# A change to a kernel

A Trainium2 kernel in raw Bass. Each change is traced through the code before it is run; then its result is given, and at the end why.

## The inputs

From the reference program:

~~~python
D_MODEL = 1024
BATCH = 1
SEQ = 512
DEPTH = 2
RMS_EPS = 1e-6
ROPE_THETA = 500000.0
HEAD_DIM = 64
ROPE_DIMS = HEAD_DIM // 4
Q_BLOCK = 128
NEG_INF = -1e30
MLSTM_HEADS = 4
MLSTM_HEAD_DIM = D_MODEL // 2 // MLSTM_HEADS
MLSTM_W = MLSTM_HEADS * MLSTM_HEAD_DIM
MLSTM_CHUNK = 64
CONV_WIDTH = 4
DIFF_HEADS = 4
DIFF_HEAD_DIM = D_MODEL // 2 // DIFF_HEADS // 2
DIFF_W = DIFF_HEADS * 2 * DIFF_HEAD_DIM
NSA_HEADS = D_MODEL // HEAD_DIM
NSA_KV_HEADS = 4
NSA_HEAD_DIM = HEAD_DIM
NSA_Q_W = NSA_HEADS * NSA_HEAD_DIM
NSA_KV_W = NSA_KV_HEADS * NSA_HEAD_DIM
CMP_BLOCK = 32
CMP_STRIDE = 16
CMP_HIDDEN = 256
SEL_BLOCK = 64
N_SEL = 6
N_LOCAL = 2
WINDOW = 256
NSA_Q_BLOCK = 32
FORCE_SCORE = 1e4
FFN_HIDDEN = -(-8 * D_MODEL // (3 * 256)) * 256
EVEN_SPLITS = (2 * MLSTM_W, MLSTM_W, MLSTM_W, MLSTM_HEADS, MLSTM_HEADS, DIFF_W, DIFF_W, DIFF_W)
ODD_SPLITS = (NSA_Q_W,) + (NSA_KV_W,) * 6 + (3 * NSA_HEADS,)
kernel_name = "hybrid_mlstm_diffattn_nsa_swiglu"
~~~

The reference program's inputs, by name, type and shape:

~~~text
x: float32 [1, 512, 1024]
l0_mix_norm: float32 [1024]
l0_w_in: float32 [1024, 3592]
l0_conv_w: float32 [4, 1024]
l0_b_igate: float32 [4]
l0_b_fgate: float32 [4]
l0_mlstm_norm: float32 [4, 128]
l0_lam_q1: float32 [64]
l0_lam_k1: float32 [64]
l0_lam_q2: float32 [64]
l0_lam_k2: float32 [64]
l0_diff_norm: float32 [4, 128]
l0_w_out: float32 [1024, 1024]
l0_ffn_norm: float32 [1024]
l0_w_gate: float32 [1024, 2816]
l0_w_up: float32 [1024, 2816]
l0_w_down: float32 [2816, 1024]
l1_mix_norm: float32 [1024]
l1_w_in: float32 [1024, 2608]
l1_cmp_pos_k: float32 [32, 64]
l1_cmp_w1_k: float32 [2048, 256]
l1_cmp_w2_k: float32 [256, 64]
l1_cmp_pos_v: float32 [32, 64]
l1_cmp_w1_v: float32 [2048, 256]
l1_cmp_w2_v: float32 [256, 64]
l1_b_gate: float32 [16, 3]
l1_w_out: float32 [1024, 1024]
l1_ffn_norm: float32 [1024]
l1_w_gate: float32 [1024, 2816]
l1_w_up: float32 [1024, 2816]
l1_w_down: float32 [2816, 1024]
final_norm: float32 [1024]
~~~

## The kernel

This version passes the check below. Parts that the changes do not touch are left out, as marked.

~~~python
from contextlib import ExitStack
import concourse.bass as bass
from concourse import mybir
ALU = mybir.AluOpType
ACT = mybir.ActivationFunctionType
AX = mybir.AxisListType
F32 = mybir.dt.float32
F32R = mybir.dt.float32r
P = 128
D = 1024
T = 512
KT = D // P
# ... lines 13 to 20 left out
NCMP, CPAD = 31, 32
CHUNKS = 16
CCOLS = GROUPS * NCMP
# ... lines 24 to 27 left out
RAW, SPL = 4, 2
# ... lines 29 to 31 left out
K_IDENT, K_ONES, K_ROPEC, K_ROPES, K_CAUSAL, K_WIN = 0, 128, 256, 768, 1280, 1792
K_CADD, K_VIS, K_TRI, K_SEL, K_KLT, K_SA, K_SB, K_HALF, K_END = 2176, 2304, 2336, 2464, 2976, 3040, 3048, 3056, 3088
# ... lines 34 to 89 left out
TILES = ([("X", b) for b in range(8)] + [("PAR", 0)]
# ... lines 91 to 93 left out
         + [("KC", 0), ("KC", 1), ("VC", 0), ("VC", 1), ("KS", 0), ("KS", 1), ("KW", 0), ("KW", 1)]
         + [("Q", m) for m in range(5)] + [("KCD", 0), ("Q", 5), ("Q", 6), ("Q", 7), ("GT", 0)]
         + [("VSW", i) for i in range(4)]
         + [("OC", k) for k in range(8)] + [("OB", k) for k in range(16)]
         + [("WO1", m) for m in range(8)] + [("UP1", t) for t in range(2 * HT)] + [("DN1", m) for m in range(8)])
# ... lines 99 to 104 stand in the diff
    bank, used, nxt, turn = {}, [0] * 8, 0, 0
    for kind, k in TILES:
        if kind in ("DN0", "DN1"):
# ... lines 108 to 134 left out
SWAP = [i + 8 if i < 8 else i - 8 if i < 16 else i for i in range(32)]
# ... lines 136 to 140 left out
def cmp_entries(unit):
    if unit not in CMP_FIRST:
        return range(0)
    return range(CMP_FIRST[unit], min([e for e in CMP_FIRST.values() if e > CMP_FIRST[unit]] + [2 * CHUNKS]))
# ... lines 145 to 175 left out
    before = ROUNDS[k - 1]
# ... lines 177 to 234 left out
def trunk(nc, A, consts, out):
    with ExitStack() as ctx:
# ... lines 237 to 243 left out
        def S(name):
            if name not in sems:
                sems[name] = ctx.enter_context(nc.semaphore(name))
            return sems[name]
        kc = place("shape_constants", K_END)
# ... lines 249 to 253 left out
        rinv = place("rinv", T)
# ... lines 255 to 257 left out
        tmp = [place(f"work{s}", 516) for s in range(4)]
# ... lines 259 to 282 left out
        def row(name, first, rows, dt=F32):
            return place(name, rows * T, dt, arena + 4 * first * T)
        qk = row("qk_m", 0, 8)
        vm = place("v_m", 4 * VMW, F32, arena + 4 * 8 * T)
        so = row("sig_o", 13, 4)
        qd = row("q_d", 17, 4)
        kd = row("k_d", 21, 4)
        vd = row("v_d", 25, 4)
        sn = [row(f"step{s}", 29 + s, 1) for s in range(8)]
        decay = [row("decay0", 13, 3), row("decay1", 29, 3), row("decay2", 25, 4)]
        nmb = row("neg_m_rows", 37, 4)
        pT = [row(f"diff_probs_T{s}", 41 + s, 1) for s in range(2)]
        osb = [place(f"head_rows{s}", P, F32, arena + 4 * (43 * T + s * P)) for s in range(2)]
        osq = place("head_squares", P, F32, arena + 4 * (43 * T + 2 * P))
        mixh = [row("mix_high_m", 4, 4, F32R), row("mix_high_d", 21, 4, F32R)]
# ... lines 298 to 303 stand in the diff
        ipre, fpre = row("i_pre", 41, 1)[0:4, :], row("f_pre", 42, 1)[0:4, :]
        gsum, godd = row("gate_sums", 43, 1)[0:64, :], row("gate_odd", 40, 1)[0:64, :]
        Gh = row("ffn_high", 0, HT, F32R)
        Gl = row("ffn_low", HT, HT, F32R)
        qraw = row("q_raw", 0, 8)
        gpre = row("gate_pre", 31, 1)[0:48, :]
        selm = row("sel_mask", 0, 4)
        tk = row("topk_work", 4, 2)
        qrot = row("q_rot", 8, 8)
        ksd = row("k_sel_dup", 16, 4)
        kwd = row("k_win_dup", 20, 4)
        vsw = row("v_sel_win", 24, 4)
        oacc = row("o_rows", 28, 8)
        kvd = [row("k_cmp_dup", 28, 4), row("v_cmp_dup", 32, 4)]
        kph = row("cmp_in_high", 36, 4, F32R)
        kpl = row("cmp_in_low", 40, 4, F32R)
        sr = [row(f"score{s}", r, 1) for s, r in enumerate((6, 41, 7, 40, 36, 37, 38, 39))]
        eT = [place(f"probs_T{s}", 8 * T, F32, y_at + 4 * 8 * T * s) for s in range(2)]
        osum = [row(f"branch_sums{s}", 42 + s, 1) for s in range(2)]
        vcb = row("vc_blocks", 42, 2)
        vhid = [row(f"v_hidden{s}", 28 + s, 1) for s in range(2)]
# ... lines 325 to 331 left out
        aux = ctx.enter_context(nc.psum_tensor("aux", [P, 4, T], F32))
        ident = kc[:, K_IDENT:K_IDENT + P]
        ones = kc[:, K_ONES:K_ONES + P]
        ropec, ropes = kc[:, K_ROPEC:K_ROPEC + T], kc[:, K_ROPES:K_ROPES + T]
# ... lines 336 to 360 left out
        def ps(tile):
            b = BANK[tile][0]
            return abank[b] if b < ABANKS else aux[:, b - ABANKS, :]
        def col(m, n=P):
            return slice(m * n, (m + 1) * n)
        def tcol(m):
            return slice(m * T, (m + 1) * T)
        def bank_free(tile):
            return S(f"bank_free{BANK[tile][0]}")
        def wait_bank(eng, tile, it=0, per=0):
            n = BANK[tile][1]
            if n:
                eng.wait_ge(bank_free(tile), n + it * per)
        def wait_taken(eng, tile, it=0, per=0):
            eng.wait_ge(bank_free(tile), BANK[tile][1] + 1 + it * per)
# ... lines 376 to 379 left out
        def load(eng, u, view, src, it=0, per=0):
            if u >= RAW:
                eng.wait_ge(S("split_low"), u - RAW + 1 + it * per)
            eng.dma_start(view, src).then_inc(S(f"raw_in{u % RAW}"), 16)
        def if_columns(w, side):
            return w[:, 0:KT * P].rearrange("p (k s g h) -> p k s g h", s=2, g=2, h=32)[:, :, side, :, 0:4]
        def split_high(act, u, it=0, per=0):
# ... lines 387 to 400 left out
            dst, src = wh[u % SPL][:, 0:w], raw[u % RAW][:, 0:w]
            if u == FIRST["IF"]:
                dst, src = if_columns(wh[u % SPL], 0), src.rearrange("p (k g h) -> p k g h", g=2, h=4)
            act.activation(dst, src, ACT.Copy).then_inc(S("split_high"), 1)
        def split_low(dve, u, it=0, per=0):
# ... lines 406 to 408 left out
            if u in HALVED:
# ... lines 410 to 413 left out
                dve.tensor_tensor(wl[u % SPL][:, w // 2:w], raw[u % RAW][:, w // 2:w],
                                  wh[u % SPL][:, w // 2:w].bitcast(F32), ALU.subtract).then_inc(S("split_low"), 1)
                return
            dve.wait_ge(S("split_high"), u + 1 + it * per)
            dst, src, high = wl[u % SPL][:, 0:w], raw[u % RAW][:, 0:w], wh[u % SPL][:, 0:w]
            if u == FIRST["IF"]:
                dst, high = if_columns(wh[u % SPL], 1), if_columns(wh[u % SPL], 0)
                src = src.rearrange("p (k g h) -> p k g h", g=2, h=4)
            dve.tensor_tensor(dst, src, high.bitcast(F32), ALU.subtract).then_inc(S("split_low"), 1)
# ... lines 423 to 432 left out
        def take_probs(eng, t):
# ... lines 434 to 439 left out
            dst = eT[b % 2].rearrange("p (h t) -> p h t", t=T)[:, n % 8:n % 8 + count, 0:w]
            src = turn_bank(("probs", t))[:, 0:count * w].rearrange("p (h t) -> p h t", h=count)
            if on_act(t):
                eng.activation(dst, src, ACT.Copy).then_inc(S("probs_by_act"), 1)
            else:
                eng.tensor_copy(dst, src).then_inc(S("probs_by_dve"), 1)
# ... lines 446 to 449 left out
        def _(sp):
            sp.dma_start(kc[:, 0:256], consts[:, 0:256]).then_inc(S("ident_in"), 16)
# ... lines 452 to 495 left out
            sp.dma_start(kc[:, 256:K_END], consts[:, 256:K_END]).then_inc(S("consts_in"), 16)
# ... lines 497 to 508 left out
        def _(pe):
# ... lines 510 to 530 left out
            def token_unit(u, tiles, j, fresh=False, behind=None):
                s = u % SPL
                unit_split(u)
                for i, tile in enumerate(tiles):
                    if j == 0:
                        wait_bank(pe, tile)
                    for kk in range(2):
# ... lines 538 to 541 left out
                        mm = mm3(ps(tile)[:, :], yh[:, y], yl[:, y], wh[s][:, tcol(kk)], wl[s][:, tcol(kk)],
# ... lines 543 to 549 left out
            def gate_spread(i):
                if i == 0:
                    pe.wait_ge(S("gate_rows"), 7)
                    pe.wait_ge(S("consts_in"), 16)
                    for t in range(TT):
                        pe.transpose(aux[:, 0, 4 * t:4 * t + 4], grow[0:4, 3 * T + t * P:3 * T + (t + 1) * P],
                                     ident[0:4, 0:4])
                        mm = pe.transpose(aux[:, 0, 16 + 4 * t:20 + 4 * t],
# ... lines 558 to 565 stand in the diff
                wait_bank(pe, tile)
                for k in range(KT):
                    both, high = wh[s][:, col(k)], wh[s][:, k * P:k * P + 64]
                    if k:
                        pe.matmul(ps(tile)[0:64, :], high, yl[:, tcol(k)], start=False, stop=False)
                    mm = pe.matmul(ps(tile)[:, :], both, yh[:, tcol(k)], start=(k == 0), stop=(k == KT - 1))
                    if k == 0:
                        pe.matmul(ps(tile)[0:64, :], high, yl[:, tcol(k)], start=False, stop=False)
                mm.then_inc(S("unit_done"), 1)
            def narrow_unit(u, tile, n):
# ... lines 576 to 578 left out
                for k in range(KT):
                    mm = mm3(ps(tile)[0:n, :], wh[s][:, k * n:(k + 1) * n], wl[s][:, k * n:(k + 1) * n],
                             yh[:, tcol(k)], yl[:, tcol(k)], k == 0, k == KT - 1)
# ... lines 582 to 631 left out
            for j in range(3):
                first_products(j, 0)
                features_in(j + 1)
                if j == 1:
                    pe.wait_ge(S("params_in"), 144)
                    wait_bank(pe, ("PAR", 0))
                    pe.transpose(ps(("PAR", 0))[:, 0:PROWS], prow[0:PROWS, 0:P], ident[0:PROWS, 0:PROWS])\
# ... lines 639 to 644 left out
            gate_unit(AT["IF", 0], ("IF", 0))
            for j in range(4):
                token_unit(AT["VM", j], [("VM", i) for i in range(4)], j, behind=gate_spread if j == 3 else None)
# ... lines 648 to 655 stand in the diff
                    if i == 0:
                        pe.wait_ge(S("rope_done"), 3 * (2 * h + 2))
                    if n == 0:
                        pe.wait_ge(S("negM_taken"), 4)
                    else:
                        pe.wait_ge(S("d_max"), 2 * n)
                    for j in range(2):
                        a = slice(64 * j, 64 * j + 64)
                        pe.matmul(aux[:, j, 0:(i + 1) * P], qd[a, h * T + i * P:h * T + (i + 1) * P],
                                  kd[a, h * T:h * T + (i + 1) * P], start=True, stop=True).then_inc(S("d_scores"), 1)
# ... lines 666 to 712 left out
            def burst(b):
# ... lines 714 to 719 left out
                if 3 <= b < 35:
                    values(b - 3)
# ... lines 722 to 729 stand in the diff
                    burst(2 * s - 4)
            def mixed_product(c, k, first, last):
                u, r = FIRST["WO0"] + c, tcol(k % 4)
                return mm3(ps(("WO0", c))[:, :], wh[u % SPL][:, col(k)], wl[u % SPL][:, col(k)],
# ... lines 734 to 851 left out
            def hidden_unit(name, j):
# ... lines 853 to 856 left out
                for cc in range(4):
                    c = 4 * j + cc
                    pe.wait_ge(S("cmp_low"), CHUNKS * (name == "C1V") + c + 1)
# ... lines 860 to 955 left out
            def first_set_scores():
                pe.wait_ge(S("dup_done"), 4)
                pe.wait_ge(S("rope_done"), 60)
# ... lines 959 to 1096 left out
        def _(act):
# ... lines 1098 to 1104 left out
            def norm_rows(n):
                act.wait_ge(S("norm_rows"), n + 1)
                act.activation(rinv, aux[:, 1, :], ACT.Copy).then_inc(S("rinv"), 1)
            def taken_scaled(dst, tile, i):
                act.activation(dst, ps(tile)[:, :], ACT.Copy, scale=rcol[:, i:i + 1]).then_inc(bank_free(tile), 1)
# ... lines 1110 to 1120 left out
            def odd_taken(q):
                m = 2 * q + 1
                act.wait_ge(S("x_turned"), m + 1)
                act.activation(hT[:, tcol(m)], ps(("X", m))[:, :], ACT.Copy).then_inc(bank_free(("X", m)), 1)
# ... lines 1125 to 1128 left out
            act.activation(wh[0][:, 0:T], raw[0][:, 0:T], ACT.Copy).then_inc(S("first_high"), 1)
# ... lines 1130 to 1133 left out
            act.activation(wh[0][:, T:2 * T], raw[0][:, T:2 * T], ACT.Copy).then_inc(S("split_high"), 1)
# ... lines 1135 to 1154 left out
            def post(u):
                name, j = stage_of(u)
                if name in ("VM", "VD") and j == 3:
                    wait_unit(act, u)
                    for i in (0, 2):
                        act.activation(v_dst(name, i), ps((name, i))[:, :].rearrange("p (h n) -> p h n", n=P), ACT.Copy,
# ... lines 1161 to 1167 stand in the diff
                    act.wait_ge(S("f_soft"), 1)
                    act.activation(grow[0:4, 0:T], grow[0:4, 0:T], ACT.Exp, scale=-1.0).then_inc(S("f_soft"), 1)
                    act.wait_ge(S("f_soft"), 2)
                    act.activation(grow[0:4, 0:T], grow[0:4, 0:T], ACT.Ln, bias=1.0).then_inc(S("f_soft"), 1)
                elif name == "VM" and j == 1:
                    act.wait_ge(S("lam_sums"), 2)
                    act.activation(lame, lams, ACT.Exp).then_inc(S("lam_exps"), 1)
                elif name == "VM" and j == 2:
                    act.wait_ge(S("u_col"), 1)
# ... lines 1177 to 1183 stand in the diff
                    norm_y(n, j)
                    if j == 7:
                        split_high(act, u + SPL)
# ... lines 1187 to 1189 left out
                elif name in ("Q", "KS", "KW", "VC"):
                    if (name, j) == ("Q", 3):
                        act.wait_ge(S("hidden_turned"), 1)
                        act.activation(hid.rearrange("p (k g n) -> p k g n", k=2, n=CPAD)[:, :, :, 0:NCMP],
                                       aux[:, 3, 0:256].rearrange("p (k m) -> p k m", m=P)[:, :, 0:CCOLS]
                                       .rearrange("p k (g n) -> p k g n", n=NCMP), ACT.Copy).then_inc(S("hidden_in"), 1)
                    if (name, j) == ("Q", 4):
                        act.wait_ge(S("kc_product"), 1)
                        kc_pairs = kcd.rearrange("p (g n) -> p g n", n=2 * CPAD)
                        for a in range(2):
                            half, other = slice(64 * a, 64 * a + 64), slice(64 - 64 * a, 128 - 64 * a)
                            act.activation(kc_pairs[other, :, col(a, CPAD)],
                                           kc[other, 0:P].rearrange("p (g n) -> p g n", n=CPAD), ACT.Copy, scale=0.0)
                            o = act.activation(kc_pairs[half, :, col(a, CPAD)],
                                               ps(("KCD", 0))[half, 0:P].rearrange("p (g n) -> p g n", n=CPAD), ACT.Copy)
                        o.then_inc(bank_free(("KCD", 0)), 1)
# ... lines 1206 to 1217 left out
                elif name == "VSW":
                    if j == 0:
                        act.wait_ge(S("hidden_turned"), 2)
                        act.wait_ge(S("v_hidden_zero"), 2)
                        for hc in range(2):
                            turned = aux[:, 3, hc * P:hc * P + CCOLS].rearrange("p (g n) -> p g n", n=NCMP)
# ... lines 1224 to 1236 left out
            def duplicate_keys(k):
                r = 8 + k
                act.wait_ge(S("rope_done"), 3 * r + 3)
                dst = ksd if k < 2 else kwd
# ... lines 1241 to 1249 left out
            def cmp_take(i):
                act.wait_ge(S("c_turned"), i + 1)
                act.activation(cT[i], aux[:, 2, :], ACT.Copy).then_inc(S("c_probsT"), 1)
            def cmp_high(e):
                v, c = e // CHUNKS, e % CHUNKS
                if c == 0:
                    wait_taken(act, (("KC", "VC")[v], 0))
                    wait_taken(act, (("KC", "VC")[v], 1))
# ... lines 1258 to 1320 left out
            def take_probs_T(n):
# ... lines 1322 to 1325 left out
                act.activation(pT[n % 2][:, 0:w], aux[:, 3, 0:w], ACT.Copy).then_inc(S("d_probsT"), 1)
# ... lines 1327 to 1353 left out
            def silu(q):
                m = q // 2 + 4 * (q % 2)
                act.wait_ge(S("conv"), 3 * (q + 1))
                act.activation(qk[:, tcol(m)], tmp[2 + q % 2][:, 0:T], ACT.Silu).then_inc(S("qk_done"), 1)
            for s in range(SLOTS):
# ... lines 1359 to 1374 left out
                if name == "O":
                    wait_taken(act, (name, j))
                    act.activation(so[:, tcol(j)], so[:, tcol(j)], ACT.Sigmoid).then_inc(S("sig_o"), 1)
# ... lines 1378 to 1405 left out
            def take_sums(b):
# ... lines 1407 to 1409 left out
                act.activation(osum[b % 2], ps(("OB", b))[:, :], ACT.Copy).then_inc(bank_free(("OB", b)), 1)
# ... lines 1411 to 1456 left out
        def _(dve):
            def norm_low(n, m, it=0, step=1):
                dve.wait_ge(S("y_high"), 8 * n + m + 1 + it * 2)
                dve.scalar_tensor_tensor(out=yl[:, tile_at(m, it, 2)], in0=hT[:, tile_at(m, it, 2)],
                                         scalar=par[:, gain_at(n, m, it)],
                                         in1=yh[:, tile_at(m, it, 2)].bitcast(F32),
                                         op0=ALU.mult, op1=ALU.subtract).then_inc(S("y_low"), 1)
            def mean_square(n):
                if n == 0:
                    dve.wait_ge(S("x_sq"), 2)
                    dve.wait_ge(S("x_sq_low"), 2)
                    src = ssx
                else:
                    dve.wait_ge(S("norm_cols"), n)
                    src = aux[:, 0, 0:8].rearrange("p (i w) -> p i w", w=2)[:, :, 0]
                dve.tensor_scalar(msq, src, 1.0 / D, EPS, ALU.mult, ALU.add).then_inc(S("msq"), 1)
# ... lines 1473 to 1477 left out
            def take(dst, tile, it=0, per=0, lo=0, hi=P, cols=slice(0, T)):
                return dve.tensor_tensor(dst, ps(tile)[lo:hi, cols], rinv[lo:hi, cols], ALU.mult)
            def even_taken(q):
                m = 2 * q
                dve.wait_ge(S("x_turned"), m + 1)
                dve.tensor_copy(hT[:, tcol(m)], ps(("X", m))[:, :]).then_inc(bank_free(("X", m)), 1)
# ... lines 1484 to 1509 left out
            dve.tensor_copy(par[:, 8:PROWS], ps(("PAR", 0))[:, 8:PROWS]).then_inc(bank_free(("PAR", 0)), 1)
# ... lines 1511 to 1527 left out
            dve.wait_ge(S("rinv"), 1)
            def lam_sums():
                for k in range(2):
                    a = lamv[:, 128 * k:128 * k + 64]
                    dve.tensor_tensor_reduce(a, a, lamv[:, 128 * k + 64:128 * k + 128], 1.0, 0.0, ALU.mult, ALU.add,
                                             lams[:, k:k + 1]).then_inc(S("lam_sums"), 1)
            def lam_full():
                dve.wait_ge(S("lam_exps"), 1)
                dve.tensor_scalar(neglam[:, 0:1], lame[:, 1:2], lame[:, 0:1], -LAM_INIT, ALU.subtract, ALU.add)\
                   .then_inc(S("neglam"), 1)
            def rope_swap(r, src):
                dve.stream_shuffle(tmp[2 + r % 2][:, 0:T], src, SWAP).then_inc(S("swapped"), 1)
            def rope_steps(r, src, dst, entries):
                s, a, b = S("rope_done"), tmp[r % 2][:, 0:T], tmp[2 + r % 2][:, 0:T]
                entries = list(entries)
                rope_swap(r, src)
                for e in entries[0:1]:
                    cmp_low(e)
                dve.wait_ge(S("swapped"), r + 1)
                dve.tensor_tensor(a, src, ropec, ALU.mult).then_inc(s, 1)
                dve.tensor_tensor(b, b, ropes, ALU.mult).then_inc(s, 1)
                for e in entries[1:2]:
                    cmp_low(e)
                dve.wait_ge(s, 3 * r + 2)
# ... lines 1552 to 1565 stand in the diff
                    gate_rows()
                elif name == "IF":
                    wait_unit(dve, u)
                    dve.wait_ge(S("small_in"), 13 * 16)
                    dve.tensor_tensor(gsum, ps(("IF", 0))[0:64, :], rinv[0:64, :], ALU.mult)
                    dve.tensor_tensor(godd, ps(("IF", 0))[64:128, :], rinv[64:128, :], ALU.mult)\
                       .then_inc(bank_free(("IF", 0)), 1)
                    wait_taken(dve, ("IF", 0))
                    dve.scalar_tensor_tensor(out=fpre, in0=gsum[32:36, :], scalar=bif[32:36, 1:2], in1=godd[32:36, :],
                                             op0=ALU.add, op1=ALU.add).then_inc(S("f_pre"), 1)
                    dve.tensor_tensor(ipre, gsum[0:4, :], godd[0:4, :], ALU.add).then_inc(S("i_pre"), 1)
                elif name == "VM" and j == 1:
                    lam_sums()
                elif name == "VM" and j == 2:
# ... lines 1580 to 1585 stand in the diff
                        dve.tensor_scalar(v_dst(name, i), ps((name, i))[:, :].rearrange("p (h n) -> p h n", n=P),
                                          rcol[:, i:i + 1], None, ALU.mult).then_inc(bank_free((name, i)), 1)
                elif name == "VSW":
                    if j == 0:
                        dve.wait_ge(S("gates_turned"), 1)
                        dve.wait_ge(S("hidden_in"), 3)
                        dve.tensor_tensor(gates.rearrange("p (i n) -> p i n", n=48),
                                          aux[:, 3, 256:448].rearrange("p (i n) -> p i n", n=48),
                                          bgate.unsqueeze(1).to_broadcast([P, TT, 48]), ALU.add)\
# ... lines 1595 to 1610 left out
                elif name in ("KS", "KW"):
                    wait_unit(dve, u)
                    r = {"KS": 8, "KW": 10}[name] + j
# ... lines 1614 to 1622 stand in the diff
                    take(qraw[:, tcol(j)], ("Q", j)).then_inc(bank_free(("Q", j)), 1)
                    wait_taken(dve, ("Q", j))
                    dve.wait_ge(S("rope_done"), 3 * r)
                    if j < 2:
                        dve.wait_ge(S("dup_done"), 3 + j)
                    rope_steps(r, qraw[:, tcol(j)], qrot[:, tcol(j)], cmp_entries((name, j)))
# ... lines 1629 to 1631 left out
                elif name in ("KC", "VC"):
                    wait_unit(dve, u)
                    if name == "KC" and j == 0:
                        mean_square(2)
                        norm_diag(2)
                        dve.wait_ge(S("rinv"), 3)
                    dst = kvd[name == "VC"]
                    for g in range(2):
                        rows_ = slice(64 * g, 64 * g + 64)
                        for half in range(2):
                            o = dve.tensor_tensor(dst[64 * half:64 * half + 64,
# ... lines 1643 to 1648 stand in the diff
                    wait_unit(dve, u)
                    take(gpre, ("GT", 0), hi=48).then_inc(bank_free(("GT", 0)), 1)
                    dve.wait_ge(S("rope_done"), 57)
                    cmp_shift(0)
                elif name == "C1V" and j == 3:
# ... lines 1654 to 1656 left out
                    dve.wait_ge(S("rope_done"), 60)
                    cmp_shift(1)
                elif name in ("WO0", "WO1"):
                    wait_unit(dve, u)
                    dve.tensor_tensor(hT[:, tcol(j)], ps((name, j))[:, :], hT[:, tcol(j)], ALU.add)\
                       .then_inc(bank_free((name, j)), 1)
# ... lines 1663 to 1665 left out
            def token_take(u, dst):
                name, _ = stage_of(u)
                dve.wait_ge(S("rows_done"), 2)
                for i in (1, 3):
                    if i == 3:
                        wait_unit(dve, u)
                    dve.tensor_scalar(dst[:, tcol(i)], ps((name, i))[:, :], rcol[:, i:i + 1], None, ALU.mult)\
                       .then_inc(bank_free((name, i)), 1)
            def cmp_shift(i):
# ... lines 1675 to 1678 left out
                dve.tensor_tensor(x3, aux[:, i % 2, :].rearrange("p (h n) -> p h n", n=CPAD),
                                  kc[:, K_CADD + i * CPAD:K_CADD + (i + 1) * CPAD].unsqueeze(1)
                                  .to_broadcast([P, 16, CPAD]), ALU.add).then_inc(S("c_masked"), 1)
# ... lines 1682 to 1686 left out
            def cmp_probs(i):
                x3 = tmp[i % 2][:, 0:T].rearrange("p (h n) -> p h n", n=CPAD)
                dve.wait_ge(S("c_exp"), i + 1)
                dve.tensor_reduce(rsum, x3, AX.X, ALU.add).then_inc(S("c_rsum"), 1)
                dve.wait_ge(S("c_rsum"), i + 1)
                dve.reciprocal(coef[:, 0:16], rsum).then_inc(S("c_coef"), 1)
                if i == 0:
                    dve.tensor_tensor(x3, x3, kc[:, K_VIS:K_VIS + CPAD].unsqueeze(1).to_broadcast([P, 16, CPAD]),
# ... lines 1695 to 1699 left out
            def cmp_low(e):
                v, c = e // CHUNKS, e % CHUNKS
                k = slice(c * CCOLS, (c + 1) * CCOLS)
                dve.wait_ge(S("cmp_high"), e + 1)
                dve.scalar_tensor_tensor(out=kpl[:, k].rearrange("p (g n) -> p g n", n=NCMP), in0=cmp_view(v, c),
                                         scalar=par[:, C_POSK + e:C_POSK + e + 1],
                                         in1=kph[:, k].bitcast(F32).rearrange("p (g n) -> p g n", n=NCMP),
                                         op0=ALU.add, op1=ALU.subtract).then_inc(S("cmp_low"), 1)
            def gate_rows():
                g = [grow[0:4, tcol(k)] for k in range(8)]
                s = S("gate_rows")
                dve.memset(g[7], 1.0).then_inc(s, 1)
                dve.wait_ge(S("f_soft"), 3)
                dve.scalar_tensor_tensor(out=g[1], in0=fpre, scalar=0.0, in1=g[0],
                                         op0=ALU.min, op1=ALU.subtract).then_inc(s, 1)
                dve.wait_ge(s, 2)
                dve.tensor_tensor_scan(g[2], g[7], g[1], 0.0, ALU.mult, ALU.add).then_inc(s, 1)
                dve.wait_ge(s, 3)
                dve.wait_ge(S("i_pre"), 1)
                dve.scalar_tensor_tensor(out=g[3], in0=ipre, scalar=bif[0:4, 0:1], in1=g[2],
                                         op0=ALU.add, op1=ALU.subtract).then_inc(s, 1)
                dve.wait_ge(s, 4)
                dve.tensor_tensor_scan(g[4], g[3], g[3], 0.0, ALU.max, ALU.max).then_inc(s, 1)
                dve.wait_ge(s, 5)
                dve.scalar_tensor_tensor(out=g[5], in0=g[2], scalar=-1.0, in1=g[4],
                                         op0=ALU.mult, op1=ALU.subtract).then_inc(s, 1)
                dve.tensor_scalar(g[6], g[4], -1.0, None, ALU.mult).then_inc(s, 1)
            def ffn_post(layer, t, c, it=0):
                n = HT * layer + t
                tile = (f"UP{layer}", 2 * t + c)
                wait_unit(dve, FIRST[f"UP{layer}"] + 2 * t + c, it, 4)
                if c == 0:
                    if t >= 2:
                        dve.wait_ge(S("ffn_prod"), n - 1 + it * 2)
                    take(tmp[2 * (t % 2)][:, 0:T], tile).then_inc(bank_free(tile), 1)
                    if t >= 1:
                        ffn_low(layer, t - 1, it)
                else:
                    take(tmp[2 * (t % 2) + 1][:, 0:T], tile).then_inc(bank_free(tile), 1)
            def ffn_low(layer, t, it=0):
                dve.wait_ge(S("ffn_high"), HT * layer + t + 1 + it * 2)
                dve.tensor_tensor(Gl[:, tile_at(t, it)], tmp[2 * (t % 2) + 1][:, 0:T],
                                  Gh[:, tile_at(t, it)].bitcast(F32), ALU.subtract).then_inc(S("ffn_low"), 1)
            def down_post(layer, m, it=0):
                wait_unit(dve, FIRST[f"DN{layer}"] + 2 * m + 1, it, 4)
                tile = (f"DN{layer}", m)
                dve.tensor_tensor(hT[:, tile_at(m, it, 2)], ps(tile)[:, :], hT[:, tile_at(m, it, 2)], ALU.add)\
                   .then_inc(bank_free(tile), 1)
                if layer == 0:
                    norm_low(2, m, it)
            def ffn(layer):
                u0, n = FIRST[f"UP{layer}"], 1 + 2 * layer
                for c in range(4):
                    split_low(dve, u0 + SPL + c)
                    if c == 0:
                        mean_square(n)
                        norm_diag(n)
                        dve.wait_ge(S("rinv"), n + 1)
# ... lines 1758 to 1779 left out
            def head_mean(n):
                m, h, i = step(n)
                dve.wait_ge(S("o_sq"), n + 1)
                if m == 0:
                    r0 = rsum[:, 2 * (n % 8):2 * (n % 8) + 1]
                    dve.scalar_tensor_tensor(out=hss[:, n:n + 1], in0=r0, scalar=r0, in1=hss[:, n:n + 1],
                                             op0=ALU.mult, op1=ALU.add).then_inc(S("o_mean"), 1)
                else:
# ... lines 1788 to 1793 left out
                    dve.tensor_tensor(hss[:, n:n + 1], hss[:, n:n + 1], d2, ALU.add).then_inc(S("o_mean"), 1)
# ... lines 1795 to 1804 left out
            def diff_mix(n):
# ... lines 1806 to 1814 left out
                dve.scalar_tensor_tensor(out=a, in0=b, scalar=coef[:, c + 1:c + 2], in1=a,
                                         op0=ALU.mult, op1=ALU.add).then_inc(S("d_mix"), 1)
# ... lines 1817 to 1849 left out
            def head_low(k, turn, cols=slice(0, T)):
# ... lines 1851 to 1853 left out
                dve.tensor_tensor(mixl[k // 4][:, r], num(k)[:, cols], mixh[k // 4][:, r].bitcast(F32), ALU.subtract)\
                   .then_inc(S("mix_low"), 1)
            for s in range(SLOTS):
# ... lines 1857 to 1859 left out
                if e >= 4:
                    head_mean(e - 4)
                wait_unit(dve, u)
# ... lines 1863 to 1873 stand in the diff
                        dve.wait_ge(S("rope_done"), 21 + 3 * q)
                        dve.memset(tmp[q][:, 0:3], 0.0).then_inc(S("cin_pad"), 1)
                    take(tmp[q % 2][:, 3:3 + T], (name, j)).then_inc(bank_free((name, j)), 1)
                else:
                    take(so[:, tcol(j)], (name, j)).then_inc(bank_free((name, j)), 1)
# ... lines 1879 to 1881 left out
                if name == "QK":
# ... lines 1883 to 1886 left out
                    for k in (2, 1, 0):
                        if k < 2:
                            dve.wait_ge(S("conv"), 3 * q + 2 - k)
                        dve.scalar_tensor_tensor(out=acc, in0=tmp[q % 2][:, k:k + T],
                                                 scalar=par[:, C_CONV + 8 * k + j:C_CONV + 8 * k + j + 1], in1=acc,
                                                 op0=ALU.mult, op1=ALU.add).then_inc(S("conv"), 1)
                if s in (7, 9, 11, 13):
                    head_low(4 + (s - 7) // 2, (s - 7) // 2)
                if s >= 17:
                    h = s - 17
                    dve.wait_ge(S("sig_o"), h + 2)
                    dve.tensor_tensor(num(h), num(h), so[:, tcol(h)], ALU.mult).then_inc(S("head_gated"), 1)
# ... lines 1899 to 1918 left out
            def select_step(k):
# ... lines 1920 to 1933 left out
                elif k == 1:
                    dve.tensor_reduce(imp, j4[:, :, 0:3], AX.X, ALU.add).then_inc(s, 1)
# ... lines 1936 to 1938 left out
                elif k == 3:
                    dve.scalar_tensor_tensor(out=i8, in0=ph.rearrange("p (g j r) -> p g j r", j=8, r=4)[:, :, 0:7, 3],
                                             scalar=0.5, in1=i8, op0=ALU.mult, op1=ALU.add).then_inc(s, 1)
# ... lines 1942 to 1958 left out
                elif k == 9:
                    dve.tensor_tensor(gt, gt, eq, ALU.add).then_inc(s, 1)
                elif k == 10:
                    dve.tensor_reduce(rank, gt.rearrange("p (b k) -> p b k", k=8), AX.X, ALU.add).then_inc(s, 1)
                else:
                    dve.tensor_scalar(selb, rank, NSEL - 0.5, -BIG, ALU.is_ge, ALU.mult).then_inc(s, 1)
            def cmp_out(i):
                dve.wait_ge(S("gates"), 1)
                for half in range(2):
# ... lines 1968 to 1970 left out
                    dve.tensor_tensor(oacc[:, i * D + half * T:i * D + (half + 1) * T].rearrange("p (h d) -> p h d", d=HD),
                                      ps(tile)[:, :].rearrange("p (h d) -> p h d", d=HD),
                                      g.unsqueeze(2).to_broadcast([P, 8, HD]), ALU.mult).then_inc(bank_free(tile), 1)
            def set_max(n):
# ... lines 1975 to 1987 left out
                dve.tensor_tensor_reduce(probs_at(n), scores_at(n), mask, -(HD ** -0.5), BIG,
                                         ALU.add, ALU.min, nmx[:, n % 16:n % 16 + 1]).then_inc(S("s_max"), 1)
# ... lines 1990 to 2010 left out
            def rows_low(q):
                i, half = ROWS[q]
                dve.wait_ge(S("mix_high"), MIXED + q + 1)
                dve.tensor_tensor(ol.rearrange("p (m t) -> p m t", t=T)[:, 4 * half:4 * half + 4, col(i)],
                                  turn_bank(("rows", q)).rearrange("p (m t) -> p m t", t=P),
                                  oh.bitcast(F32).rearrange("p (m t) -> p m t", t=T)[:, 4 * half:4 * half + 4, col(i)],
                                  ALU.subtract).then_inc(S("mix_low"), 1)
# ... lines 2018 to 2047 left out
            for h in range(2):
                tokens = slice(256 * h, 256 * h + 256)
                dve.wait_ge(S("half_done"), h + 1)
                dve.tensor_tensor(hT[:, 7 * T + 256 * h:7 * T + 256 * h + 256], ps(("DN1", 7 - h))[:, tokens],
                                  hT[:, 7 * T + 256 * h:7 * T + 256 * h + 256], ALU.add).then_inc(S("half_added"), 1)
                dve.wait_ge(S("half_cols"), h + 1)
                dve.tensor_scalar(msq[:, 2 * h:2 * h + 2],
                                  aux[:, 0, 4 * h:4 * h + 4].rearrange("p (i w) -> p i w", w=2)[:, :, 0],
                                  1.0 / D, EPS, ALU.mult, ALU.add).then_inc(S("msq"), 1)
# ... lines 2057 to 2062 left out
        def _(pool):
# ... lines 2064 to 2077 left out
                pool.dma_start(w2v[:, col(hc, HD)], A["l1_cmp_w2_v"][hc * P:(hc + 1) * P, :])\
                   .then_inc(S("small_in"), 16)
# ... lines 2080 to 2093 stand in the diff
                pool.wait_ge(S("sq_sum"), base + m + 1 + it * 2)
                pool.tensor_tensor(tmp[0][:, 0:T], tmp[0][:, 0:T], tmp[1 + m % 2][:, 0:T], ALU.add)\
# ... lines 2096 to 2121 left out
            def decay_log(h, i):
                d = decay_of(h, i)
                if h == 0:
                    pool.wait_ge(S("negM_taken"), 4)
# ... lines 2126 to 2135 left out
            def decay_cut(h):
# ... lines 2137 to 2139 left out
                for i in range(TT):
                    d = decay_of(h, i)[:, col(i)]
                    o = pool.tensor_tensor(d, d, kc[:, K_TRI:K_TRI + P], ALU.mult)
# ... lines 2143 to 2155 left out
                        decay_cut(h)
            rms(0)
            pool.wait_ge(S("consts_in"), 16)
# ... lines 2159 to 2166 stand in the diff
            for m in range(KT):
                sum_square(1, m)
            ffn(0)
            rms(2)
            def select_masks():
                pool.wait_ge(S("topk"), 12)
                selb = tk[:, 224:256]
                for g in range(4):
                    pool.tensor_tensor(selm[:, tcol(g)].rearrange("p (j t) -> p j t", j=8),
                                       kc[:, K_CAUSAL:K_CAUSAL + T].rearrange("p (j t) -> p j t", j=8),
                                       selb[:, 8 * g:8 * g + 8].unsqueeze(2).to_broadcast([P, 8, 64]), ALU.add)\
                        .then_inc(S("topk"), 1)
            for b in range(NSETS // 8):
# ... lines 2180 to 2186 left out
                pool.tensor_tensor(o, o, tmp[b % 2][:, 0:T], ALU.add).then_inc(S("o_added"), 1)
# ... lines 2188 to 2217 left out
~~~

## The check

Each version is built for the chip and then run in the instruction-level simulator with its race detector on. The run must end, and the outputs must be finite and agree with the reference within bounds. A version can fail by a data race, a semaphore race, a deadlock, NaN or inf, wrong values, a read of memory that it has not written, or a refusal by the build. The simulator fills memory that was never written with NaN and refuses most reads of bytes that still belong to an earlier tile.

## Change 1, to the kernel above

~~~diff
--- before.py
+++ after.py
@@ -99,6 +99,7 @@
 SLOTS = 20
 SLOT0 = AT["QD", 0]
 DECAY_AT = (9, 15, 19, 23)
+SPREAD = (1, 2, 1, 0)
 def block_at(i):
     return i * (i + 1) // 2 * P
 def plan_banks():
@@ -298,6 +299,9 @@
         mixl = [row("mix_low_m", 0, 4, F32R), row("mix_low_d", 17, 4, F32R)]
         xnat = row("x_rows", 29, 8)
         grow = row("gate_rows", 29, 8)
+        rcos = [row("rinv_cos0", 3, 1), row("rinv_cos1", 14, 1)]
+        rsin = [row("rinv_sin0", 7, 1), row("rinv_sin1", 15, 1)]
+        kturn = row("key_turned", 13, 1)
         prow = row("param_rows", 37, 1)
         lamv = row("lam_vectors", 38, 1)
         xsq = row("x_squares", 39, 2)
@@ -558,8 +562,10 @@
                                           grow[0:4, 5 * T + t * P:5 * T + (t + 1) * P], ident[0:4, 0:4])
                     mm.then_inc(S("gate_cols"), 1)
                 else:
-                    pe.matmul(aux[:, i, :], kc[0:4, K_SEL + (i - 1) * P:K_SEL + i * P],
-                              grow[0:4, 6 * T:7 * T], start=True, stop=True).then_inc(S("negM_rows"), 1)
+                    if i == 3:
+                        pe.wait_ge(S("negM_taken"), 1)
+                    pe.matmul(aux[:, SPREAD[i - 1], :], kc[:, K_SEL + (i - 1) * P:K_SEL + i * P],
+                              grow[:, 6 * T:7 * T], start=True, stop=True).then_inc(S("negM_rows"), 1)
             def gate_unit(u, tile):
                 s = u % SPL
                 unit_split(u)
@@ -648,8 +654,8 @@
             def last_spread():
                 pe.wait_ge(S("exp_negm"), 1)
                 pe.wait_ge(S("u_col"), 1)
-                pe.matmul(aux[:, 0, :], kc[0:4, K_SEL + 3 * P:K_SEL + 4 * P],
-                          grow[0:4, 6 * T:7 * T], start=True, stop=True).then_inc(S("negM_rows"), 1)
+                pe.matmul(aux[:, SPREAD[3], :], kc[:, K_SEL + 3 * P:K_SEL + 4 * P],
+                          grow[:, 6 * T:7 * T], start=True, stop=True).then_inc(S("negM_rows"), 1)
             def scores(n):
                 m, h, i = step(n)
                 if m == 0:
@@ -722,8 +728,6 @@
                 if 5 <= b < 37:
                     head_turn(b - 5)
             for s in range(SLOTS):
-                if s == 0:
-                    pe.wait_ge(S("negM_taken"), 3)
                 mid = last_spread if s == 0 else (lambda b=2 * s - 5: burst(b)) if s >= 3 else None
                 feature_unit(SLOT0 + s, UNIT_LIST[SLOT0 + s], mid=mid)
                 if s >= 2:
@@ -1161,7 +1165,7 @@
                                        scale=rcol[:, i:i + 1]).then_inc(bank_free((name, i)), 1)
                     if name == "VM":
                         act.wait_ge(S("negM_rows"), 4)
-                        act.activation(nmb[:, tcol(3)], aux[:, 0, :], ACT.Copy).then_inc(S("negM_taken"), 1)
+                        act.activation(nmb[:, tcol(3)], aux[:, SPREAD[3], :], ACT.Copy).then_inc(S("negM_taken"), 1)
                 elif name == "IF":
                     act.wait_ge(S("f_pre"), 1)
                     act.activation(grow[0:4, 0:T], fpre, ACT.Abs).then_inc(S("f_soft"), 1)
@@ -1177,7 +1181,7 @@
                     act.activation(em2col, aux[:, 0, 16:32], ACT.Exp, scale=2.0).then_inc(S("exp_negm"), 1)
                     for h in range(3):
                         act.wait_ge(S("negM_rows"), h + 1)
-                        act.activation(nmb[:, tcol(h)], aux[:, 1 + h, :], ACT.Copy).then_inc(S("negM_taken"), 1)
+                        act.activation(nmb[:, tcol(h)], aux[:, SPREAD[h], :], ACT.Copy).then_inc(S("negM_taken"), 1)
                 elif name in ("WO0", "WO1"):
                     n = 1 + 2 * int(name[2])
                     wait_taken(act, (name, j))
@@ -1552,14 +1556,23 @@
                 dve.tensor_tensor(dst, a, b, ALU.add).then_inc(s, 1)
                 for e in entries[2:]:
                     cmp_low(e)
-            def rope_first_key():
-                s, a, b = S("rope_done"), tmp[1][:, 0:T], tmp[3][:, 0:T]
-                dve.wait_ge(s, 3)
-                dve.wait_ge(S("swapped"), 2)
-                dve.tensor_tensor(a, a, ropec, ALU.mult).then_inc(s, 1)
-                dve.tensor_tensor(b, b, ropes, ALU.mult).then_inc(s, 1)
-                dve.wait_ge(s, 5)
-                dve.tensor_tensor(kd[:, 0:T], a, b, ALU.add).then_inc(s, 1)
+            def scaled_angles(layer):
+                dve.tensor_tensor(rcos[layer], ropec, rinv, ALU.mult).then_inc(S("angles"), 1)
+                dve.tensor_tensor(rsin[layer], ropes, rinv, ALU.mult).then_inc(S("angles"), 1)
+            def rotated(r, layer, tile, dst, turned, entries=()):
+                s, b, entries = S("rope_done"), tmp[2 + r % 2][:, 0:T], list(entries)
+                dve.wait_ge(S("angles"), 2 * layer + 2)
+                dve.tensor_tensor(b, ps(tile)[:, :], rsin[layer], ALU.mult).then_inc(S("sin_part"), 1)
+                dve.tensor_tensor(dst, ps(tile)[:, :], rcos[layer], ALU.mult).then_inc(bank_free(tile), 1)
+                dve.wait_ge(S("sin_part"), r + 1)
+                dve.stream_shuffle(turned, b, SWAP).then_inc(S("swapped"), 1)
+                for e in entries[0:1]:
+                    cmp_low(e)
+                dve.wait_ge(S("swapped"), r + 1)
+                wait_taken(dve, tile)
+                dve.tensor_tensor(dst, dst, turned, ALU.subtract).then_inc(s, 3)
+                for e in entries[1:]:
+                    cmp_low(e)
             def post(u):
                 name, j = stage_of(u)
                 if name == "VM" and j == 0:
@@ -1580,6 +1593,7 @@
                     dve.wait_ge(S("gate_cols"), 1)
                     dve.tensor_copy(ucol, aux[:, 0, 0:16]).then_inc(S("u_col"), 1)
                     lam_full()
+                    scaled_angles(0)
                 elif name in ("VM", "VD") and j == 3:
                     wait_unit(dve, u)
                     for i in (1, 3):
@@ -1614,9 +1628,7 @@
                     dve.wait_ge(S("rope_done"), 3 * r)
                     if r >= 10:
                         dve.wait_ge(S("dup_done"), r - 9)
-                    take(tmp[r % 2][:, 0:T], (name, j)).then_inc(bank_free((name, j)), 1)
-                    wait_taken(dve, (name, j))
-                    rope_steps(r, tmp[r % 2][:, 0:T], tmp[r % 2][:, 0:T], cmp_entries((name, j)))
+                    rotated(r, 1, (name, j), tmp[r % 2][:, 0:T], kturn, cmp_entries((name, j)))
                 elif name == "Q":
                     wait_unit(dve, u)
                     r = 12 + j
@@ -1643,6 +1655,8 @@
                                                       (2 * j + g) * T:(2 * j + g + 1) * T - half],
                                                   ps((name, j))[rows_, half:T], rinv[rows_, half:T], ALU.mult)
                     o.then_inc(bank_free((name, j)), 1)
+                    if (name, j) == ("VC", 0):
+                        scaled_angles(1)
                     for e in cmp_entries((name, j)):
                         cmp_low(e)
                 elif name == "GT":
@@ -1863,11 +1877,7 @@
                 if name in ("QD", "KD"):
                     if s >= 2:
                         dve.wait_ge(S("rope_done"), 3 * (s - 1))
-                    take(tmp[s % 2][:, 0:T], (name, j)).then_inc(bank_free((name, j)), 1)
-                    wait_taken(dve, (name, j))
-                    rope_swap(s, tmp[s % 2][:, 0:T])
-                    if s == 1:
-                        rope_first_key()
+                    rotated(s, 0, (name, j), (kd if s % 2 else qd)[:, tcol(j)], tmp[s % 2][:, 0:T])
                 elif name == "QK":
                     q = s - 8
                     if q < 2:
@@ -2080,14 +2090,6 @@
             def rms(n):
                 pool.wait_ge(S("msq"), n + 1)
                 pool.tensor_tensor(rcol, msq, neghalf[:, 0:4], ALU.pow).then_inc(S("rcol"), 1)
-            def rope(r, src, dst):
-                s = S("rope_done")
-                pool.wait_ge(S("swapped"), r + 1)
-                a, b = tmp[r % 2][:, 0:T], tmp[2 + r % 2][:, 0:T]
-                pool.tensor_tensor(a, src, ropec, ALU.mult).then_inc(s, 1)
-                pool.tensor_tensor(b, b, ropes, ALU.mult).then_inc(s, 1)
-                pool.wait_ge(s, 3 * r + 2)
-                pool.tensor_tensor(dst, a, b, ALU.add).then_inc(s, 1)
             def sum_square(n, m, it=0):
                 base = 9 * (n - 1)
                 pool.wait_ge(S("sq"), 8 * (n - 1) + m + 1 + it * 2)
@@ -2159,8 +2161,6 @@
             for s in range(SLOTS):
                 if s >= 2:
                     work(2 * s - 4)
-                if s < 8 and s != 1:
-                    rope(s, tmp[s % 2][:, 0:T], (kd if s % 2 else qd)[:, tcol(s // 2)])
                 if s >= 2:
                     work(2 * s - 3)
             clear_sum(1)
~~~

### Trace

1. Hunks in order.
- `SPREAD = (1, 2, 1, 0)`: aux banks for the four negM rows.
- New rows: `rcos` 3 and 14, `rsin` 7 and 15, `kturn` 13.
- `gate_spread`: bank `SPREAD[i - 1]`, a wait `negM_taken >= 1` at i == 3, operands widened from `kc[0:4, …]`, `grow[0:4, …]` to `kc[:, …]`, `grow[:, 6T:7T]`.
- `last_spread`: same widening, bank 0.
- PE slot loop: `negM_taken >= 3` at s == 0 removed.
- ACT: copies read `aux[:, SPREAD[h], :]`.
- DVE: `rope_first_key` removed; `scaled_angles` and `rotated` added; semaphores `angles`, `sin_part`, `swapped`, `rope_done`, `bank_free`.
- `scaled_angles(0)` at VM j == 2; `rotated` for KS/KW; `scaled_angles(1)` at ("VC", 0); `rotated` for QD/KD.
- Pool: `rope` and its call removed.

2. The widened matmul: who writes `grow[:, 6T:7T]`? `grow = row("gate_rows", 29, 8)`, so columns 6T to 7T are arena row 35. The printed writers under the name `gate_rows` are these:
- `gate_rows()`: `g = [grow[0:4, tcol(k)] …]`, with `dve.tensor_scalar(g[6], g[4], -1.0, None, ALU.mult)`.
- The ACT lines on `grow[0:4, 0:T]`.

All of them cover partitions 0 to 3. The matmul at i = 1 now contracts over 128 partitions and reads partitions 4 to 127 of row 35. No hunk adds a memset, and no printed line writes them under this name.

3. What those bytes hold. `xnat = row("x_rows", 29, 8)` covers the same rows 29 to 36, under another name. It is the natural-layout input of 4 token tiles × 1024 = 8T columns, and the X transposes use it at the start. Its load is in left-out lines. At the time of `gate_spread`, partitions 4 to 127 of row 35 therefore belong to `x_rows`, not to `gate_rows`. `sn`, `decay1` and `oacc` also overlap there, but they are written later. The simulator refuses most reads of bytes that still belong to an earlier tile. Had `x_rows` left them unwritten, the read would be of unwritten memory, which is the same class of failure. The body of `place` is left out. Each `row` call passes its own name at an explicit address, which makes them distinct tensors on shared bytes.

4. Is the read ordered and legal, so that it is reached? At i == 0 the PE waits `gate_rows >= 7` and `consts_in >= 16`. `gate_rows()` increments seven times: memset, g1, g2, g3, g4, g5, g6. `kc[:, 256:K_END]` is loaded on all partitions, and K_SEL runs 2464 to 2976, which is 4 × 128 columns. The shapes are K = 128, M = 128, N = 512 fp32, one bank, both operands starting at partition 0, so they are legal for the build. Numerically, zero rows 4 to 127 of the selector would cancel finite x values. The constants are built in left-out lines. The ownership check concerns the read itself and applies whatever the product is. The read happens at VM j == 3, i = 1, on every schedule.

5. Bank rotation of the spread.
- i = 1 writes bank 1 and sets `negM_rows` = 1; i = 2 writes bank 2 and sets 2.
- i = 3 waits `negM_taken >= 1`, then writes bank 1 and sets 3.
- ACT h = 0 waits `negM_rows >= 1`, copies bank 1 and increments `negM_taken` to 1. That closes the overwrite of bank 1.
- ACT h = 1 reads bank 2 after 2; h = 2 reads bank 1 after 3.
- `last_spread` writes bank 0 after `exp_negm` and `u_col`, and ACT copies it after `negM_rows >= 4`.

Can the new wait deadlock? ACT in VM j == 2 needs `u_col >= 1`. That needs `gate_cols`, which the PE increments at i == 0, before the i == 3 wait. DVE then needs `lam_exps` from ACT's j == 1 block, which comes earlier. No cycle appears in the printed lines.

6. Removed wait `negM_taken >= 3`. The old spread used banks 1 to 3, and the wait kept slot 0's writes off them until the copies ended. Bank 3 is no longer used by the spread. `scores` at n == 0 still waits `negM_taken >= 4` before writing `aux[:, 0]` and `aux[:, 1]`. Which bank ("QD", 0) gets is decided in `plan_banks`, which is left out. The remaining use of banks 1 and 2 cannot be checked from the printed lines.

7. `scaled_angles(0)`. It writes rows 3 and 7, which lie inside `qk` (rows 0 to 7), and reads `ropec`, `ropes` and `rinv`.
- `rinv >= 1` was waited earlier on DVE.
- No printed DVE wait on `consts_in` precedes it. DVE does wait `gate_cols >= 1`, which the PE increments after its `consts_in` wait, so the order holds through the PE.
- `silu(q)` writes m = q//2 + 4(q%2). Row 3 is q = 6 and row 7 is q = 7, at slots 15 and 16, after `conv` counts that DVE makes later than the last `rotated` at s = 7.
- The first writer under the new names is `scaled_angles` itself, full width.

In any case it follows `gate_cols`, while the PE goes from i = 0 straight to the i = 1 matmul.

8. `rotated` counts, layer 0.
- r = 0: `angles >= 2` is met by two increments. `sin_part` goes to 1 and the wait is r + 1 = 1. `swapped` goes to 1, and `rope_done` += 3 gives 3.
- r = 3: waits 4 and 4, `rope_done` = 12.
- r = 7: `rope_done` = 24.
- The PE wait `3 * (2h + 2)` gives 6, 12, 18, 24, which matches.
- `21 + 3q` gives 21 and 24 and guards the memsets of `tmp[0]` and `tmp[1]`, last read as `turned` at s = 6 and 7.
- `b` and `turned` are reused at s + 2 behind `rope_done >= 3(s - 1)`.
- The read of `dst` follows `wait_taken`, and the read of `turned` follows `swapped`.

9. Layer 1. r = 8 to 11 wait `angles >= 4`. ("VC", 0) precedes KS in TILES, so the count is reached. `sin_part` continues 9 to 12. The Q units use `rope_steps` with `swapped >= r + 1` from r = 12, which is consistent: 12 increments earlier plus one. `kturn` is reused each r behind `rope_done >= 3r`. Rows 13 to 15 lie in `qrot` tiles 5 to 7, which are written at r = 17 to 19, later on DVE. They also overlap `ffn_high`, whose readers end before DN0 completes and so before the VC unit.

10. Arithmetic. The old form is x·cos + swap(x)·sin, with `rinv` folded into x. The new form is x·cos − swap(x·sin). These agree when the sin table changes sign between rows i and i + 8 and is zero on the unrotated rows. That is the form a signed rotation table has, but its construction is left out. Each product has one PSUM input, which is legal on DVE.

11. Weighing. The semaphore counts, the bank 1 reuse and the rotary rewrite close on printed waits. The removed `negM_taken >= 3` leaves a possible bank conflict that depends on unseen planning, and it would come later, at slot 0. Earlier, and certain on every schedule, is the matmul `aux[:, SPREAD[0], :]` reading `grow[:, 6 * T:7 * T]`, of which only partitions 0 to 3 were written under that name. The forecast is a refused read of bytes still held by `x_rows`.

Verdict before the run: it reads memory that it has not written, or goes out of bounds (chance of passing: 12 in 100).

### Result

The version read memory that it had not written, or went out of bounds.

~~~text
RuntimeError: Attempt to read data for sbuf tensor gate_rows_116 (id: 73) accessed memory that's potentially conflicting with
  - x_rows_115 (line 243, 
~~~

## Trying a fix

Steps 2 and 3 found it: the message's `gate_rows_116` is the widened `grow[:, 6 * T:7 * T]`, and `x_rows_115` is `xnat`, on the same rows 29 to 36. The cut message gives no partitions. Both spread matmuls must read only the four written partitions; `last_spread` repeats the slip.

~~~diff
--- before.py
+++ after.py
@@ -565,6 +565,6 @@
                     if i == 3:
                         pe.wait_ge(S("negM_taken"), 1)
-                    pe.matmul(aux[:, SPREAD[i - 1], :], kc[:, K_SEL + (i - 1) * P:K_SEL + i * P],
-                              grow[:, 6 * T:7 * T], start=True, stop=True).then_inc(S("negM_rows"), 1)
+                    pe.matmul(aux[:, SPREAD[i - 1], :], kc[0:4, K_SEL + (i - 1) * P:K_SEL + i * P],
+                              grow[0:4, 6 * T:7 * T], start=True, stop=True).then_inc(S("negM_rows"), 1)
             def gate_unit(u, tile):
                 s = u % SPL
@@ -655,6 +655,6 @@
                 pe.wait_ge(S("exp_negm"), 1)
                 pe.wait_ge(S("u_col"), 1)
-                pe.matmul(aux[:, SPREAD[3], :], kc[:, K_SEL + 3 * P:K_SEL + 4 * P],
-                          grow[:, 6 * T:7 * T], start=True, stop=True).then_inc(S("negM_rows"), 1)
+                pe.matmul(aux[:, SPREAD[3], :], kc[0:4, K_SEL + 3 * P:K_SEL + 4 * P],
+                          grow[0:4, 6 * T:7 * T], start=True, stop=True).then_inc(S("negM_rows"), 1)
             def scores(n):
                 m, h, i = step(n)
~~~

With `0:4` on both operands, each matmul reads only what `g[6]` wrote, behind `gate_rows >= 7`, and contracts over four partitions as the passing kernel did. The bank order in `SPREAD` and the rotary rewrite stay, and no count changes. A second fault could still show: the removed `negM_taken >= 3` relies on the unprinted bank of `("QD", 0)`, and `rotated` relies on the sign layout of the sine table. Both likely hold, so passing is likely. Chance of passing: 83 in 100.

The patched version passed the check.

The passing run confirms that slicing both operands to `0:4` cures the fault; the patched version was not run on a chip. It gives up only the widening to 128 partitions and keeps `SPREAD` and the rotary rewrite. "Must read only the four written partitions" is too strong: writing zeros to the rest of row 35 under `gate_rows` first, after the last use of `x_rows`, would also meet the rule. The forecast's "Both likely hold" was a guess at left-out lines. No run tested the two hunks separately.

## Why change 1 failed

The rule that decides the case is the simulator's: most reads of bytes that still belong to an earlier tile, this matmul's among them, are refused under a new name. It stands in the check and in the message. Before the change, the slice `0:4` on both operands kept the read within the partitions that `g[6]` had written.

On a chip the harm of the failing version is unsettled, as it was not run there. The stale x values cancel only if selector rows 4 to 127 are zero, and the code that builds them is left out.

The trace in hindsight. Steps 2 and 3 decided it, and they hold on who wrote and who owned the bytes. Of the later tensors that step 3 says overlap there, `decay1` covers rows 29 to 31 and does not reach row 35. Step 8 mixes its indices: the reuse at s + 2 stands behind `rope_done` of 3(s + 1), since 3(s - 1) is the wait of slot s; its conclusion is unchanged. Step 3 rested on the unprinted load of `xnat` and on `place`; the message settles who held the bytes. Step 6 left the removed `negM_taken >= 3` open, and step 10 left the sign of the sin table open. The patched version keeps both parts of the change as they were and passed, so the simulator found no race there and the values agreed. The selector's contents on rows 4 to 127, raised in step 4, remain unseen.

To carry over. When a read is widened in an arena of aliased tensors, list which bytes were written under that tensor's name before the read, and which earlier tensor holds the rest.
